# A change to a kernel

A Trainium2 kernel in raw Bass. Each change is traced through the code before it is run; then its result is given, and at the end why.

## The inputs

From the reference program:

~~~python
D_MODEL = 1024
BATCH = 1
SEQ = 1024
DEPTH = 2
DEC_BATCH = 8
DEC_SEQ = 1
PAST_LEN = 1024
PAGE_SIZE = 128
S5_WIDTH = D_MODEL // 2
S5_GROUP = 16
S5_GROUPS = S5_WIDTH // S5_GROUP
S5_STATE = 64
MLSTM_WIDTH = D_MODEL - S5_WIDTH
MLSTM_HEAD_DIM = 128
MLSTM_HEADS = MLSTM_WIDTH // MLSTM_HEAD_DIM
MLSTM_CHUNK = 64
ATT_HEAD_DIM = 128
ATT_HEADS = D_MODEL // ATT_HEAD_DIM
ATT_KV_HEADS = 2
ATT_GROUP = ATT_HEADS // ATT_KV_HEADS
ATT_WIDTH = ATT_HEADS * ATT_HEAD_DIM
IDX_HEADS = 8
IDX_DIM = 64
TOPK_MAX = 256
Q_BLOCK = 128
D_FF = 4 * D_MODEL
EPS = 1e-6
IN0_SIZES = (S5_WIDTH, MLSTM_WIDTH, MLSTM_WIDTH, MLSTM_WIDTH, MLSTM_WIDTH, MLSTM_HEADS, MLSTM_HEADS)
IN1_SIZES = (ATT_WIDTH, ATT_KV_HEADS * ATT_HEAD_DIM, ATT_KV_HEADS * ATT_HEAD_DIM, IDX_HEADS * IDX_DIM, IDX_DIM, IDX_HEADS)
IN0_WIDTH = sum(IN0_SIZES)
IN1_WIDTH = sum(IN1_SIZES)
kernel_name = "hybrid_s5_mlstm_dsa_decoder_step"
~~~

The reference program's inputs, by name, type and shape:

~~~text
x_prompt: float32 [1, 1024, 1024]
x_sample: float32 [8, 1, 1024]
state_s5_re: float32 [8, 32, 64]
state_s5_im: float32 [8, 32, 64]
state_mlstm_c: float32 [8, 4, 128, 128]
state_mlstm_n: float32 [8, 4, 128]
state_mlstm_m: float32 [8, 4]
cache_k: float32 [80, 128, 2, 128]
cache_v: float32 [80, 128, 2, 128]
cache_kidx: float32 [80, 128, 64]
page_table: int32 [8, 8]
norm_mix: float32 [2, 1024]
norm_mlp: float32 [2, 1024]
norm_final: float32 [1024]
w_in0: float32 [1024, 2568]
s5_lam_re: float32 [32, 64]
s5_lam_im: float32 [32, 64]
s5_log_dt: float32 [32]
s5_b_re: float32 [32, 64, 16]
s5_b_im: float32 [32, 64, 16]
s5_c_re: float32 [32, 16, 64]
s5_c_im: float32 [32, 16, 64]
s5_d: float32 [512]
w_glu: float32 [512, 512]
b_glu: float32 [512]
b_igate: float32 [4]
b_fgate: float32 [4]
w_out0: float32 [1024, 1024]
w_in1: float32 [1024, 2120]
w_out1: float32 [1024, 1024]
w_up: float32 [2, 1024, 4096]
w_down: float32 [2, 4096, 1024]
~~~

## The kernel

This version passes the check below. Parts that the changes do not touch are left out, as marked.

~~~python
import math
from contextlib import ExitStack
import concourse.bass as bass
import concourse.mybir as mybir
F32 = mybir.dt.float32
F32R = mybir.dt.float32r
I32 = mybir.dt.int32
ALU = mybir.AluOpType
ACT = mybir.ActivationFunctionType
AX_X = mybir.AxisListType.X
P = 128
D = 1024
KT = D // P
T = 1024
B = 8
N = T + B
CHUNKS = 3
CH = N // CHUNKS
TB = T // P
FF_GROUPS = 4
EPS = 1e-6
# ... lines 22 to 48 left out
        self.sem = ctx.enter_context(nc.semaphore(name))
        self.base = 0
    def at(self, n):
        return n + self.base
    def passed(self, n):
        self.base += n
class Tiles:
    pass
class Machine:
    def __init__(self, ctx, nc, ins, outs):
        self.nc, self.ctx = nc, ctx
        self.ins, self.outs = ins, outs
        def sb(name, shape, dt=F32):
            return ctx.enter_context(nc.sbuf_tensor(name, shape, dt))
        self.left, self.mixed, self.ahead, self.right = ExitStack(), ExitStack(), ExitStack(), ExitStack()
        self.layer = 0
        self.resid = sb("resid", [P, KT, N])
        self.inv_rms = sb("inv_rms", [P, N])
        self.mark = sb("mark", [P, 4])
        self.ident = sb("ident", [P, P])
        self.ones = sb("ones", [P, P])
        self.w_hi = sb("w_hi", [P, 2, KT, P])
        self.w_lo = sb("w_lo", [P, 2, KT, P])
        self.w_raw = sb("w_raw", [P, 2, KT, P])
        self.raw = [self.w_raw[:, slot] for slot in range(2)]
        self.vec_rows = sb("vec_rows", [48, P])
        self.vecs = sb("vecs", [P, 48])
        self.g_mix = [self.vecs[:, 0:8], self.vecs[:, 8:16]]
# ... lines 77 to 82 stand in the diff
            return Signal(ctx, nc, name)
        self.w_loaded0 = signal("w_loaded0")
        self.w_loaded1 = signal("w_loaded1")
        self.unit_done = signal("unit_done")
        self.set_free = signal("set_free")
        self.consts_set = signal("consts_set")
        self.norm_g = signal("norm_g")
        self.w_split = signal("w_split")
        self.lo_ready = signal("lo_ready")
        self.sq_used = signal("sq_used")
        self.mean_part = signal("mean_part")
        self.sq_done = signal("sq_done")
        self.ssq_done = signal("ssq_done")
        self.mean_set = signal("mean_set")
        self.inv_done = signal("inv_done")
# ... lines 98 to 101 left out
        self.evac_a = signal("evac_a")
        self.evac_b = signal("evac_b")
        self.pe_a = signal("pe_a")
        self.pe_b = signal("pe_b")
        self.pe_c = signal("pe_c")
        self.pe_d = signal("pe_d")
        self.pe_e = signal("pe_e")
        self.act_a = signal("act_a")
# ... lines 110 to 112 left out
        self.dve_a = signal("dve_a")
        self.dve_b = signal("dve_b")
# ... lines 115 to 142 left out
    def tile(self, stack, name, shape, side="left"):
        return stack.enter_context(self.nc.sbuf_tensor(f"{name}{self.layer}", shape, F32, side=side))
def place_wide(m, name="proj", rows=20):
    m.proj = m.tile(m.right, name, [P, rows, N], side="right")
def place_in(m, layer):
    m.left.close()
    m.right.close()
    m.layer = layer
    m.last_width = 36 if layer == 0 else IDIM + IH
    if layer == 0:
        m.gates = m.tile(m.right, "gates", [36, 1, N], side="right")
        m.x_hi = m.tile(m.left, "in_x_hi", [P, KT, N])
        m.x_lo = m.tile(m.left, "in_x_lo", [P, KT, N])
# ... lines 156 to 162 stand in the diff
    m.last_lo = m.tile(m.left, "in_last_lo", [P, KT, m.last_width])
    if layer == 0:
        m.last_raw = m.tile(m.left, "in_last_raw", [P, KT, m.last_width])
        m.ring = [m.tile(m.left, f"in_ring{slot}_", [P, N]) for slot in range(2)]
# ... lines 167 to 180 left out
def place_out(m):
# ... lines 182 to 186 left out
    m.x_hi = m.tile(m.left, "out_x_hi", [P, KT, N])
    m.x_lo = m.tile(m.left, "out_x_lo", [P, KT, N])
    m.relu = m.sq = [m.tile(m.left, f"relu_{slot}_", [P, N])[:] for slot in range(2)]
def place_mlp(m):
    m.h_hi, m.h_lo = m.x_hi, m.x_lo
    m.x_hi, m.x_lo = m.next_hi, m.next_lo
def token_cols(n):
    return slice(n * CH, (n + 1) * CH)
def phase_load_x(m):
    nc = m.nc
    place_wide(m, "x_rows")
# ... lines 198 to 217 stand in the diff
            nc.gpsimd.memset(m.ident[:], 0.0)
            nc.gpsimd.memset(m.ones[:], 1.0)
            nc.gpsimd.memset(m.eps[:], EPS)
# ... lines 221 to 236 stand in the diff
                last.then_inc(m.pe_a.sem, 1)
            pe.wait_ge(m.dma_c.sem, m.dma_c.at(16))
            for k in range(KT):
# ... lines 240 to 251 stand in the diff
                               ("norm_final", 40, 8)):
                src = m.ins[name]
                src = src.rearrange("l (k p) -> (l k) p", p=P) if len(src.shape) == 2 else src.rearrange("(k p) -> k p", p=P)
                act.dma_start(m.vec_rows[r:r + n, :], src).then_inc(m.norm_g.sem, 16)
            def squares(n, x, t):
                act.drain()
                return nc.scalar.activation(sq[0:n], x, ACT.Square, accum_out=ssq[0:n, t:t + 1])
            act.wait_ge(m.dve_b.sem, m.dve_b.at(1))
# ... lines 260 to 274 stand in the diff
            V.memset(m.inv_rms[:, 0:1], 0.0).then_inc(m.set_free.sem, 2)
            V.memset(m.inv_rms[:, 1:2], 0.0).then_inc(m.unit_done.sem, 2)
            V.memset(m.inv_rms[:, 2:3], 0.0).then_inc(m.w_split.sem, 2)
# ... lines 278 to 308 stand in the diff
    sp.wait_ge(m.w_split.sem, m.w_split.at(2 * j + slot - 1))
    sp.dma_start(m.raw[slot], src).then_inc(w_loaded.sem, 16)
# ... lines 311 to 314 left out
def split_unit(pool, m, slot, j):
    w_loaded = m.w_loaded1 if slot else m.w_loaded0
    pool.wait_ge(w_loaded.sem, w_loaded.at(16 * j + 16))
    pool.wait_ge(m.unit_done.sem, m.unit_done.at(2 * j + slot - 1))
    split(pool, m, m.raw[slot], m.w_hi[:, slot], m.w_lo[:, slot]).then_inc(m.w_split.sem, 1)
def split(pool, m, x, hi, lo):
    one = m.ones[:, 0:x.shape[2]].unsqueeze(1).to_broadcast(list(x.shape))
    m.nc.gpsimd.tensor_tensor(parts(hi), x, one, ALU.mult)
    pool.drain()
    return m.nc.gpsimd.tensor_tensor(parts(lo), x, hi, ALU.subtract)
# ... lines 325 to 330 left out
def unit_matmuls(pe, m, slot, j, x_hi, x_lo, ready=None):
    banks = [m.ps[3 * slot + c][:, 0:CH] for c in range(CHUNKS)]
    pe.wait_ge(m.w_split.sem, m.w_split.at(2 * j + slot + 1))
    pe.wait_ge(m.set_free.sem, m.set_free.at(2 * j + slot + 1))
    for k in range(KT):
        if ready:
            ready(k)
        last = product_parts(m.nc, banks, m.w_hi[:, slot, k, :], m.w_lo[:, slot, k, :], x_hi[:, k], x_lo[:, k],
                             k == 0, k == KT - 1)
    last.then_inc(m.unit_done.sem, 1)
# ... lines 341 to 345 left out
def scaled_tile(act, m, x_hi, gain, k):
    return m.nc.scalar.mul(parts(x_hi[:, k, :]), m.resid[:, k, :], gain[:, k:k + 1]).then_inc(m.tiles_ready.sem, 1)
def low_tile(dve, m, x_hi, x_lo, gain, k, before=0):
# ... lines 349 to 351 left out
def square_tile(act, m, k, before=0):
    if k >= 3:
        act.wait_ge(m.sq_used.sem, m.sq_used.at(before * (KT - 1) + k - 2))
    m.nc.scalar.activation(m.sq[k % 2] if k else m.inv_rms[:], m.resid[:, k, :], ACT.Square).then_inc(m.sq_done.sem, 1)
def add_square(dve, m, k, before=0):
    dve.wait_ge(m.sq_done.sem, m.sq_done.at(before * KT + k + 1))
    if k:
        dve.drain()
        m.nc.vector.tensor_tensor(m.inv_rms[:], m.inv_rms[:], m.sq[k % 2], ALU.add).then_inc(m.sq_used.sem, 1)
def norm_ready(pe, m):
    def ready(k):
# ... lines 363 to 365 left out
def last_tile_act(act, m, gain):
    scaled_tile(act, m, m.x_hi, gain, KT - 1)
    square_tile(act, m, KT - 1)
    act.wait_ge(m.mean_set.sem, m.mean_set.at(1))
    m.nc.scalar.activation(m.inv_rms[:], m.inv_rms[:], ACT.Sqrt).then_inc(m.inv_done.sem, 1)
def last_tile_dve(dve, m, gain):
    low_tile(dve, m, m.x_hi, m.x_lo, gain, KT - 1)
    add_square(dve, m, KT - 1)
    for c in range(CHUNKS):
        dve.wait_ge(m.ssq_done.sem, m.ssq_done.at(c + 1))
        ins = m.nc.vector.tensor_scalar(m.inv_rms[:, token_cols(c)], m.ps[6 + c % 2][:, 0:CH], 1.0 / D, EPS, ALU.mult, ALU.add)
        if c == 0:
            ins.then_inc(m.mean_part.sem, 1)
    dve.drain()
    m.nc.vector.reciprocal(m.inv_rms[:], m.inv_rms[:]).then_inc(m.mean_set.sem, 1)
    dve.wait_ge(m.inv_done.sem, m.inv_done.at(1))
def first_units(pe, m):
    nc = m.nc
    tile_ready = norm_ready(pe, m)
    def ready(k):
        if k == KT - 2:
            pe.wait_ge(m.sq_used.sem, m.sq_used.at(KT - 1))
            for c in range(CHUNKS):
                if c == 2:
                    pe.wait_ge(m.mean_part.sem, m.mean_part.at(1))
                nc.tensor.matmul(m.ps[6 + c % 2][:, 0:CH], m.ones[:], m.inv_rms[:, token_cols(c)], start=True, stop=True
                                 ).then_inc(m.ssq_done.sem, 1)
        tile_ready(k)
    unit_matmuls(pe, m, 0, 0, m.x_hi, m.x_lo, ready=ready)
# ... lines 395 to 407 left out
        self.at = 0
    def take(self, *shape, parts=P):
        n = math.prod(shape)
        ap = self.flat[0:parts, self.at:self.at + n]
        self.at += n
        assert self.at <= self.flat.shape[1], self.at
        names = "abcd"[:len(shape)]
        spec = " ".join(names)
        return ap if len(shape) == 1 else ap.rearrange(f"p ({spec}) -> p {spec}", **dict(zip(names[1:], shape[1:])))
# ... lines 417 to 425 left out
    at = a.at
# ... lines 427 to 464 left out
    at = {}
# ... lines 466 to 473 left out
    for b, slot in enumerate(((11, 6), (12, 1), (12, 6), (13, 3), (15, 5), (16, 0), (16, 4), (17, 1))):
        put(*slot, "swap_in", b)
    for b, slot in enumerate(((12, 3), (13, 0), (13, 5), (14, 0), (16, 2), (16, 7), (17, 4), (17, 7))):
        put(*slot, "swap_out", b)
    for i, slot in enumerate(((14, 4), (14, 6), (15, 0), (15, 1), (15, 2), (17, 2), (17, 5), (17, 6), (18, 1), (18, 4),
                              (18, 6))):
# ... lines 480 to 483 left out
    order = [("lam", 0), ("s0", 0)]
    for slot in sorted(at):
        order += at[slot]
    return at, order, {task: n for n, task in enumerate(order)}
def phase_in0(m):
    nc = m.nc
    w_in = m.ins["w_in0"].rearrange("(k p) n -> p k n", p=P)
# ... lines 491 to 494 left out
    units = 20
# ... lines 496 to 498 left out
    C1 = 6.28125
    C2 = TWO_PI - C1
# ... lines 501 to 506 stand in the diff
        eng.wait_ge(m.side_done.sem, m.side_done.at(side_no[task] + 1))
    def free(*task):
# ... lines 509 to 517 left out
    with nc.Block() as block:
        @block.gpsimd
        def _(pool):
# ... lines 521 to 527 left out
            pool.drain()
            nc.gpsimd.affine_select(out=s.swap, in_=s.swap, compare_op=ALU.not_equal, fill=1.0, base=GS,
                                    pattern=[[-1, P]], channel_multiplier=1)
# ... lines 531 to 537 stand in the diff
                split_unit(pool, m, u % 2, u // 2)
                if u == 13:
                    both_freed(pool, "m1", len(tri) - 1)
# ... lines 541 to 544 left out
        def _(sp):
            def load(u):
                load_unit(sp, m, u % 2, u // 2, w_in[:, :, u * P:u * P + P])
            def store(u):
                if u < 16:
                    sp.wait_ge(m.set_free.sem, m.set_free.at(u + 3))
                else:
# ... lines 552 to 557 stand in the diff
            sp.dma_start(s.dt, m.ins["s5_log_dt"].partition_broadcast(P)).then_inc(m.dma_a.sem, 16)
            for part, name in enumerate(("re", "im")):
                for half in (top, bot):
                    sp.dma_start(s.c_rows[:, part, :, half], m.ins["s5_c_" + name].rearrange("(t g) c s -> (g c) t s", t=4)
                                 ).then_inc(m.dma_b.sem, 16)
            for at, name in enumerate(("re", "im", "re")):
# ... lines 564 to 569 left out
            sp.dma_start(m.spill, m.resid[:]).then_inc(m.x_stored.sem, 16)
            sp.wait_ge(m.pool_a.sem, m.pool_a.at(1))
            with nc.allow_non_contiguous_dma("16 bytes a row"):
                sp.dma_start(wg[:, :, 0:4], w_in[:, :, 2560:2564]).then_inc(m.dma_d.sem, 16)
                sp.dma_start(wg[:, :, 32:36], w_in[:, :, 2564:2568]).then_inc(m.dma_d.sem, 16)
            load(2)
            load(3)
            for u in range(units):
                store(u)
                if u + 4 < units:
                    load(u + 4)
            for slot in range(2):
                load_unit(sp, m, slot, units // 2, w_out[:, :, slot * P:slot * P + P])
            for slot in range(2):
                sp.wait_ge(m.ring_out[slot].sem, m.ring_out[slot].at(16 * units // 2))
        @block.tensor
# ... lines 586 to 592 stand in the diff
                pe.wait_ge(m.dma_a.sem, m.dma_a.at(80))
                for part in range(2):
                    last = nc.tensor.transpose(bank("lam", 0)[:, G * part:G * part + G], s.lam_rows[:, part, :],
                                               m.ident[0:G, 0:G])
# ... lines 597 to 653 left out
            def final(_):
# ... lines 655 to 657 left out
                nc.tensor.transpose(out[0:G, 0:P], s.bp[:, :, NC], m.ident[:])
                for a in range(2):
                    last = nc.tensor.transpose(out[:, P + P * a:2 * P + P * a],
                                               s.sv[:, 4 * a:4 * a + 4, :].rearrange("p b g -> p (b g)"), m.ident[:])
# ... lines 662 to 668 stand in the diff
                def beside(step, u=u):
                    for kind, i in side_at.get((u, step), ()):
                        kinds[kind](i)
                unit_matmuls(pe, m, u % 2, u // 2, m.x_hi, m.x_lo, ready=beside)
            pe.wait_ge(m.pool_a.sem, m.pool_a.at(2))
            pe.wait_ge(m.set_free.sem, m.set_free.at(units + 1))
            for step in range(KT):
                last = product_parts(nc, [m.ps[chunk][0:36, 0:CH] for chunk in range(CHUNKS)], m.last_hi[:, step],
                                     m.last_lo[:, step], m.x_hi[:, step], m.x_lo[:, step], step == 0, step == KT - 1)
            last.then_inc(m.pe_a.sem, 1)
        @block.scalar
# ... lines 680 to 685 stand in the diff
            nc.scalar.activation(s.tmp[:, 0, :], s.tmp[:, 0, :], ACT.Exp).then_inc(m.act_b.sem, 1)
            act.wait_ge(m.dve_c.sem, m.dve_c.at(1))
# ... lines 688 to 699 left out
            def et(i):
                done(act, "et", i)
                nc.scalar.copy(s.et[:, quad(i)].rearrange("p g n -> p (g n)"), bank("et", i)).then_inc(free("et", i), 1)
# ... lines 703 to 735 left out
            def final(_):
# ... lines 737 to 739 left out
                nc.scalar.copy(fin[:, P:3 * P], out[:, P:3 * P]).then_inc(m.fin_set.sem, 1)
# ... lines 741 to 747 left out
            def gate(u):
                act.wait_ge(m.set_free.sem, m.set_free.at(u + 3))
                nc.scalar.activation(m.ring[u % 2][:], m.ring[u % 2][:], ACT.Sigmoid).then_inc(m.o_gated.sem, 1)
# ... lines 751 to 759 left out
            act.wait_ge(m.y_out.sem, m.y_out.at(16 * 2 * (SC + 1)))
            act.wait_ge(m.stored.sem, m.stored.at(64))
# ... lines 762 to 769 stand in the diff
                    dve.wait_ge(m.ring_out[u % 2].sem, m.ring_out[u % 2].at(16 * (u // 2)))
                out = m.ring[u % 2]
                for c in range(CHUNKS):
                    src, r, dst = m.ps[3 * (u % 2) + c][:, 0:CH], m.inv_rms[:, token_cols(c)], out[:, token_cols(c)]
# ... lines 774 to 1076 left out
    for slot, q in enumerate(m.side_free):
        q.passed(len([n for n in range(len(side_order) - 1) if n % 2 == slot]))
    for q in m.ring_out:
# ... lines 1080 to 1085 stand in the diff
    place_mixer(m)
    w_glu = m.wts[:].rearrange("p a b c -> p (a b c)").rearrange("p (k n) -> p k n", k=4)
    y = m.normed[:, 4:8, :]
    u = m.hidden[:, 0:4, :]
    x = Carver(m.resid[:])
    inner = x.take(4, N)
    gated = x.take(4, N)
    with nc.Block() as block:
        @block.sync
        def _(sp):
            for k in range(4):
                load = (m.dma_c, m.dma_d, m.dma_e, m.dma_f)[k]
                sp.dma_start(y[:, k], m.y_dram[k * P:(k + 1) * P]).then_inc(load.sem, 16)
                sp.dma_start(u[:, k], m.s5_dram[k * P:(k + 1) * P]).then_inc(load.sem, 16)
# ... lines 1100 to 1104 left out
        def _(dve):
            V = nc.vector
            for k in range(4):
                load = (m.dma_c, m.dma_d, m.dma_e, m.dma_f)[k]
                dve.wait_ge(load.sem, load.at(32))
# ... lines 1110 to 1152 left out
    for load in (m.dma_c, m.dma_d, m.dma_e, m.dma_f):
# ... lines 1154 to 1292 left out
def phase_ml_chunks(m):
# ... lines 1294 to 1299 left out
    with nc.Block() as block:
        @block.sync
        def _(sp):
            def stage(c, slot, first):
                if not first:
                    sp.wait_ge(m.dve_e.sem, m.dve_e.at(c - 1))
                load = m.dma_b if slot else m.dma_a
                sp.dma_start(s.stage[slot], m.ml_dram[:, :, bass.ds(c * MC, MC)]).then_inc(load.sem, 16)
# ... lines 1308 to 1318 left out
        def _(pe):
            def scores(c, slot, first):
                load = m.dma_b if slot else m.dma_a
                pe.wait_ge(load.sem, load.at((c - slot) * 8 + 16))
# ... lines 1323 to 1335 left out
            def combine(c, slot, first):
# ... lines 1337 to 1347 left out
                last.then_inc(m.pe_b.sem, 1)
            def turn(c):
# ... lines 1350 to 1352 left out
                last.then_inc(m.pe_c.sem, 1)
# ... lines 1354 to 1367 left out
            nc.tensor.transpose(ps_a[0:MH, 0:P], s.c_state[:, :, DH], m.ident[:]).then_inc(m.pe_d.sem, 1)
        @block.scalar
        def _(act):
            def chunk(c, first):
# ... lines 1372 to 1379 left out
                if not first:
                    act.wait_ge(m.pe_b.sem, m.pe_b.at(c))
# ... lines 1382 to 1387 left out
                act.wait_ge(m.pe_b.sem, m.pe_b.at(c + 1))
# ... lines 1389 to 1397 left out
            nc.scalar.copy(s.n_rows[0:MH, 0], ps_a[0:MH, 0:P]).then_inc(m.act_d.sem, 1)
# ... lines 1399 to 1407 left out
        def _(dve):
            V = nc.vector
            def chunk(c, slot, first):
                dve.wait_ge(m.pe_a.sem, m.pe_a.at(c + 1))
                dve.wait_ge(m.pool_a.sem, m.pool_a.at(c + 1))
                if not first:
                    dve.wait_ge(m.pe_b.sem, m.pe_b.at(c))
# ... lines 1415 to 1434 left out
                if not first:
                    dve.wait_ge(m.pe_c.sem, m.pe_c.at(c))
                V.tensor_tensor(s.h_tok, s.num[:, :, 0:DH], s.den[:, 0].unsqueeze(2).to_broadcast([P, MH, DH]),
                                ALU.mult).then_inc(m.dve_c.sem, 1)
                dve.wait_ge(m.pe_c.sem, m.pe_c.at(c + 1))
# ... lines 1440 to 1456 left out
def phase_ml_samples(m):
# ... lines 1458 to 1467 left out
    with nc.Block() as block:
        @block.sync
        def _(sp):
            sp.dma_start(s.n_rows[0:B * MH, 0], m.ins["state_mlstm_n"].rearrange("b h k -> (b h) k")).then_inc(m.dma_c.sem, 16)
            def load(b, slot, first):
                if not first:
                    sp.wait_ge(m.act_a.sem, m.act_a.at(b - 1))
                sem = m.dma_b if slot else m.dma_a
                sp.dma_start(c_old[slot], m.ins["state_mlstm_c"][bass.ds(b, 1)].rearrange("b h k v -> k (b h) v")
                             ).then_inc(sem.sem, 16)
# ... lines 1478 to 1518 left out
        def _(act):
# ... lines 1520 to 1534 left out
            act.wait_ge(m.pe_b.sem, m.pe_b.at(1))
            nc.scalar.copy(s.n_rows[0:B * MH, 1], m.ps[2][0:B * MH, 0:P]).then_inc(m.act_b.sem, 1)
        @block.vector
        def _(dve):
# ... lines 1539 to 1549 left out
            dve.wait_ge(m.pe_b.sem, m.pe_b.at(1))
# ... lines 1551 to 1558 left out
            def alone(b, slot):
                V.tensor_scalar(v_one[slot], v_tok, m.ident[0:B, bass.ds(b, 1)], None, ALU.mult).then_inc(m.dve_a.sem, 1)
            def update(b, slot, last_pair):
                dve.wait_ge(m.pe_c.sem, m.pe_c.at(b + 1))
# ... lines 1563 to 1593 left out
def phase_out(m, w_name, layer):
# ... lines 1595 to 1599 left out
    x_hi, x_lo = m.x_hi, m.x_lo
    with nc.Block() as block:
        @block.sync
        def _(sp):
            sp.dma_start(m.resid[:, 0:KT // 2], m.spill[:, 0:KT // 2]).then_inc(m.x_back.sem, 16)
            sp.dma_start(m.resid[:, KT // 2:], m.spill[:, KT // 2:]).then_inc(m.dma_a.sem, 16)
# ... lines 1606 to 1621 left out
        def _(act):
            for k in range(KT):
                nc.scalar.copy(parts(x_hi[:, k]), m.normed[:, k]).then_inc(m.tiles_ready.sem, 1)
# ... lines 1625 to 1653 left out
        last = nc.vector.tensor_tensor(x, m.ps[3 * slot + c][:, 0:CH], x, ALU.add)
    last.then_inc(m.set_free.sem, 1)
def phase_mlp(m, layer):
# ... lines 1657 to 1659 left out
    w_in = m.ins["w_in1"].rearrange("(k p) n -> p k n", p=P)
    per_group = 2 * KT
    units = FF_GROUPS * per_group
# ... lines 1663 to 1665 left out
    with nc.Block() as block:
# ... lines 1667 to 1717 left out
        def _(act):
            last_tile_act(act, m, m.g_mlp[layer])
            with act.Fori(0, FF_GROUPS * KT // 2) as i:
                for slot in range(2):
# ... lines 1722 to 1726 left out
                    nc.scalar.copy(parts(x), m.relu[slot]).then_inc(m.act_a.sem, 1)
# ... lines 1728 to 1783 left out
def phase_final(m):
# ... lines 1785 to 1789 left out
    sums, root = st[:, 0], st[:, 1]
# ... lines 1791 to 1796 left out
    with nc.Block() as block:
# ... lines 1798 to 1808 left out
        def _(pe):
# ... lines 1810 to 1825 left out
            last.then_inc(m.ssq_done.sem, 1)
# ... lines 1827 to 1829 left out
        def _(act):
            square_tile(act, m, KT - 1)
            nc.scalar.mul(m.resid[:, KT - 1, :], m.resid[:, KT - 1, :], m.g_final[:, KT - 1:KT]).then_inc(m.act_a.sem, 1)
            act.wait_ge(m.mean_set.sem, m.mean_set.at(1))
            nc.scalar.activation(root, root, ACT.Sqrt).then_inc(m.inv_done.sem, 1)
            act.wait_ge(m.inv_done.sem, m.inv_done.at(1))
            for t in range(n_out):
                act.wait_ge(m.pe_a.sem, m.pe_a.at(t + 1))
                nc.scalar.mul(y[0:rows(t), t, 0:512], halves(t)[0], root[0:rows(t), t:t + 1]).then_inc(m.act_b.sem, 1)
        @block.vector
        def _(dve):
# ... lines 1841 to 1844 left out
            dve.wait_ge(m.ssq_done.sem, m.ssq_done.at(1))
# ... lines 1846 to 1848 left out
            V.reciprocal(root, sums).then_inc(m.mean_set.sem, 1)
            dve.wait_ge(m.inv_done.sem, m.inv_done.at(1))
# ... lines 1851 to 1863 left out
Q_UNITS, KV_UNITS, QI_UNITS = 8, 4, 4
def score_width(i):
    return P * (i + 1)
def l1_tiles(m):
# ... lines 1868 to 1877 left out
    x = Carver(m.small[:])
# ... lines 1879 to 1882 left out
    s.table = x.take(B * PAGES, parts=1).bitcast(I32)
    s.q_s = x.take(B, AH)
    s.cand = x.take(TB)
# ... lines 1886 to 1891 stand in the diff
    s.need = x.take(TB)
    s.limit = x.take(TB)
# ... lines 1894 to 1897 left out
    s.same = x.take(B, PAGES, parts=SB)
    s.before = x.take(B, PAGES, parts=SB)
# ... lines 1900 to 1916 left out
def phase_in1(m):
    nc = m.nc
    w_in = m.ins["w_in1"].rearrange("(k p) n -> p k n", p=P)
    units = QI_UNITS
    M = IDIM + IH
    place_in(m, 1)
    with nc.Block() as block:
        @block.gpsimd
        def _(pool):
            split_unit(pool, m, 1, 0)
            pool.wait_ge(m.dma_a.sem, m.dma_a.at(16))
            split(pool, m, m.last_raw, m.last_hi[:], m.last_lo[:]).then_inc(m.pool_a.sem, 1)
# ... lines 1929 to 1931 left out
        def _(sp):
            sp.dma_start(m.last_raw, w_in[:, :, IN1_QI + units * P:IN1_QI + units * P + M]).then_inc(m.dma_a.sem, 16)
            for u in range(2, units):
                load_unit(sp, m, u % 2, u // 2, w_in[:, :, IN1_QI + u * P:IN1_QI + u * P + P])
            sp.dma_start(m.spill, m.resid[:]).then_inc(m.x_stored.sem, 16)
# ... lines 1937 to 1940 left out
        def _(pe):
# ... lines 1942 to 1945 left out
            pe.wait_ge(m.set_free.sem, m.set_free.at(units + 1))
# ... lines 1947 to 1972 left out
def phase_rows(m):
# ... lines 1974 to 1978 left out
    half = TB // 2
    with nc.Block() as block:
# ... lines 1981 to 2006 left out
        @block.gpsimd
        def _(pool):
# ... lines 2009 to 2014 stand in the diff
                nc.gpsimd.affine_select(out=s.score[i], in_=s.score[i], compare_op=ALU.is_ge, fill=NEG, base=P * i,
                                        pattern=[[-1, score_width(i)]], channel_multiplier=1)
            nc.gpsimd.affine_select(out=s.last_row, in_=s.last_row, compare_op=ALU.is_equal, fill=0.0, base=1 - PAGES,
                                    pattern=[[-PAGES, B]], channel_multiplier=1)
            nc.gpsimd.affine_select(out=s.same, in_=s.same, compare_op=ALU.is_ge, fill=0.0, base=0,
                                    pattern=[[-PAGES, B], [0, PAGES]], channel_multiplier=1)
            pool.drain()
            nc.gpsimd.affine_select(out=s.same, in_=s.same, compare_op=ALU.is_ge, fill=0.0, base=PAGES - 1,
# ... lines 2023 to 2037 left out
def phase_index(m):
# ... lines 2039 to 2046 left out
    with nc.Block() as block:
        @block.sync
        def _(sp):
            for b in range(B):
                if b >= 4:
                    sp.wait_ge(m.pe_c.sem, m.pe_c.at(b - 3))
# ... lines 2053 to 2057 left out
        def _(pe):
# ... lines 2059 to 2069 left out
            def weights_and_new():
                pe.wait_ge(m.dve_b.sem, m.dve_b.at(1))
                nc.tensor.matmul(turned[:, 0:SB], m.ones[0:IH, :], s.w_row.rearrange("p b h -> p (b h)"), start=True, stop=True)
                nc.tensor.matmul(turned[:, SB:2 * SB], m.ones[0:IDIM, :], s.qk_new.rearrange("p b h -> p (b h)"),
                                 start=True, stop=True).then_inc(m.pe_b.sem, 1)
            def turn_keys(b):
# ... lines 2076 to 2083 left out
                last.then_inc(m.pe_c.sem, 1)
# ... lines 2085 to 2100 left out
            nc.tensor.transpose(turned[0:SB, 0:PAGE], s.tok_score.rearrange("p b j -> p (b j)"), m.ident[:]
                                ).then_inc(m.pe_b.sem, 1)
# ... lines 2103 to 2114 left out
        def _(dve):
# ... lines 2116 to 2119 left out
            V.tensor_tensor(by_h(s.qk_new), by_h(s.qi_s[0:IDIM, :, 0]),
                            x[0:IDIM, KI, T:N].unsqueeze(1).to_broadcast([IDIM, IH, B]), ALU.mult).then_inc(m.dve_b.sem, 1)
            def weights_and_new():
                dve.wait_ge(m.pe_b.sem, m.pe_b.at(1))
# ... lines 2124 to 2138 left out
            def keep_keys(b):
                dve.wait_ge(m.pe_c.sem, m.pe_c.at(b + 1))
# ... lines 2141 to 2143 left out
            for n, (i, h) in enumerate(steps):
# ... lines 2145 to 2149 left out
                else:
                    ins = V.scalar_tensor_tensor(s.score[i], rect[n % 2][:, 0:w], s.w_tok[:, i, h:h + 1], s.score[i],
# ... lines 2152 to 2165 left out
            dve.wait_ge(m.pe_b.sem, m.pe_b.at(2))
            V.tensor_copy(s.page_score[:, 0:PAGE], turned[0:SB, 0:PAGE])
        @block.gpsimd
        def _(pool):
            for i in range(2, TB):
                pool.wait_ge(m.dve_a.sem, m.dve_a.at(IH * (i - 1)))
                diag = s.score[i][:, i * P:(i + 1) * P]
# ... lines 2173 to 2184 left out
def phase_topk(m):
# ... lines 2186 to 2200 left out
    x_hi, x_lo = m.x_hi, m.x_lo
# ... lines 2202 to 2208 left out
    w_in = m.ins["w_in1"].rearrange("(k p) n -> p k n", p=P)
    w_out = m.ins["w_out1"].rearrange("(k p) n -> p k n", p=P)
    units = Q_UNITS + KV_UNITS
# ... lines 2212 to 2220 left out
        at = 3 * (u % 2) if u < Q_UNITS else 0
# ... lines 2222 to 2227 left out
    with nc.Block() as block:
        @block.sync
        def _(sp):
            def load(u):
                load_unit(sp, m, u % 2, u // 2, w_in[:, :, u * P:u * P + P])
            def store(u):
                sp.wait_ge(m.set_free.sem, m.set_free.at(u + 3))
                sp.dma_start(m.q_dram[:, u], m.proj[:, u % 2]).then_inc(m.ring_out[u % 2].sem, 16)
            def load_keys(b):
                for j in range(PAGES):
                    page = sp.value_load(s.table[0:1, b * PAGES + j:b * PAGES + j + 1], min_val=0, max_val=n_pages - 1)
                    if j == 0 and b >= 2:
                        sp.wait_ge(m.pe_b.sem, m.pe_b.at(KVH * (b - 1)))
# ... lines 2241 to 2255 left out
            sp.wait_ge(m.unit_done.sem, m.unit_done.at(units))
# ... lines 2257 to 2267 left out
        def _(pe):
            def unit_step(n):
                u, k = n // KT, n % KT
                if k == 0:
                    pe.wait_ge(m.w_split.sem, m.w_split.at(u + 1))
# ... lines 2273 to 2277 left out
            def turn_keys(t):
# ... lines 2279 to 2288 left out
                last.then_inc(m.pe_b.sem, 1)
            def key_logits(t):
# ... lines 2291 to 2296 left out
                last.then_inc(m.pe_c.sem, 1)
            def rows(t):
                n = P if t < TB else B
                cols = slice(t * P, t * P + n)
                if t == 0:
                    pe.wait_ge(m.set_free.sem, m.set_free.at(units + 2))
# ... lines 2303 to 2320 left out
            t = BITS - first_turn
            n = unit_steps(BITS - 1).stop
# ... lines 2323 to 2340 stand in the diff
            while t < 2 * B - 1:
                t += 1
                next_keys()
            key_logits(2 * B - 1)
            pe.wait_ge(m.dve_d.sem, m.dve_d.at(1))
            nc.tensor.matmul(news[:, 0:SB], m.ones[:], s.new_logit.rearrange("p b h -> p (b h)"), start=True, stop=True
# ... lines 2347 to 2350 left out
        def _(act):
            def copy_keys(t):
                act.wait_ge(m.pe_b.sem, m.pe_b.at(t + 1))
                if t >= 2:
                    act.wait_ge(m.pe_c.sem, m.pe_c.at(t - 1))
# ... lines 2356 to 2376 left out
        def _(dve):
# ... lines 2378 to 2428 left out
            for step in range(BITS):
                k = BITS - 1 - step
                for mark, (i, x, n) in zip(marks, sets):
# ... lines 2432 to 2439 stand in the diff
                dve.wait_ge(m.act_a.sem, m.act_a.at(step + 1))
                V.tensor_tensor(s.keep[:, 1:TB], s.cnt[:, 1:TB], s.after[:, 1:TB], ALU.is_le)
# ... lines 2442 to 2444 left out
                ins = V.scalar_tensor_tensor(s.cand.bitcast(I32), s.keep, k, s.base, ALU.logical_shift_left, ALU.bitwise_or)
# ... lines 2446 to 2463 left out
            for i in by_act:
                V.tensor_tensor(s.tau[:, i:i + 1], s.cand[:, i:i + 1], s.after[:, i:i + 1], ALU.add)
# ... lines 2466 to 2468 left out
            for i, x, n in sets[1:3] + sets[0:1] + sets[3:]:
                w = x.shape[1]
# ... lines 2471 to 2477 stand in the diff
                        ins = V.tensor_tensor(s.new_logit[:, :, g * AG:(g + 1) * AG], s.q_s[:, :, g * AG:(g + 1) * AG],
                                              m.proj[:, KT1 + g, T:N].unsqueeze(2).to_broadcast([P, B, AG]), ALU.mult)
# ... lines 2480 to 2507 left out
            dve.wait_ge(m.pe_c.sem, m.pe_c.at(2 * B))
# ... lines 2509 to 2527 left out
def phase_attend(m):
# ... lines 2529 to 2544 left out
    with nc.Block() as block:
# ... lines 2546 to 2549 left out
        def _(pe):
# ... lines 2551 to 2564 left out
            def turn_probs(n):
# ... lines 2566 to 2574 left out
                last.then_inc(m.pe_b.sem, 1)
            def values(n):
# ... lines 2577 to 2585 left out
                last.then_inc(m.pe_c.sem, 1)
            def turn(n):
# ... lines 2588 to 2590 left out
                nc.tensor.transpose(ps_ot[:, 0:P], o_tok[n % 2], m.ident[:]).then_inc(m.pe_d.sem, 1)
# ... lines 2592 to 2603 left out
        def _(dve):
            V = nc.vector
            def mask(n):
# ... lines 2607 to 2610 left out
                if n >= 2:
                    dve.wait_ge(m.pe_b.sem, m.pe_b.at(n - 1))
# ... lines 2613 to 2616 left out
            def copy_t(n):
                i, h = heads[n]
                half = dve_blocks(i)
                dve.wait_ge(m.pe_b.sem, m.pe_b.at(n + 1))
                if n >= 2:
                    dve.wait_ge(m.pe_c.sem, m.pe_c.at(n - 1))
# ... lines 2623 to 2625 left out
            def norm(n):
                a = 4 * (n % 4)
                dve.wait_ge(m.pe_c.sem, m.pe_c.at(n + 1))
# ... lines 2629 to 2643 left out
        def _(act):
# ... lines 2645 to 2651 left out
            def copy_t(n):
                i, h = heads[n]
                half = dve_blocks(i)
                act.wait_ge(m.pe_b.sem, m.pe_b.at(n + 1))
                if n >= 2:
                    act.wait_ge(m.pe_c.sem, m.pe_c.at(n - 1))
                nc.scalar.copy(probs_t[n % 2][:, half:i + 1].rearrange("p a n -> p (a n)"), by_act[:, 0:(i + 1 - half) * P]
                               ).then_inc(m.act_b.sem, 1)
            def out(n):
                i, h = heads[n]
                act.wait_ge(m.pe_d.sem, m.pe_d.at(n + 1))
                nc.scalar.copy(m.normed[:, h, i * P:(i + 1) * P], ps_ot[:, 0:P]).then_inc(m.act_c.sem, 1)
# ... lines 2664 to 2677 left out
def phase_attend_samples(m):
# ... lines 2679 to 2686 left out
    small, o_bank = m.ps[0], m.ps[2]
# ... lines 2688 to 2695 left out
    with nc.Block() as block:
# ... lines 2697 to 2701 left out
        def _(dve):
# ... lines 2703 to 2707 left out
            V.tensor_scalar(s.top_d, m.ident[0:BH, 0:BH], s.top_t[:, 0:1], None, ALU.mult).then_inc(m.dve_a.sem, 1)
# ... lines 2709 to 2720 left out
            V.tensor_tensor(by_j, by_j, flat3(s.total).unsqueeze(1).to_broadcast([P, PAGES, BH]), ALU.mult).then_inc(m.dve_c.sem, 1)
# ... lines 2722 to 2728 left out
            dve.wait_ge(m.pe_b.sem, m.pe_b.at(B))
# ... lines 2730 to 2740 left out
        def _(pe):
            pe.wait_ge(m.dve_a.sem, m.dve_a.at(1))
            nc.tensor.transpose(small[0:BH, 0:P], flat3(s.top), m.ident[:]).then_inc(m.pe_a.sem, 1)
            pe.wait_ge(m.dve_a.sem, m.dve_a.at(2))
            nc.tensor.matmul(small[:, P:P + BH], m.ones[0:BH, :], s.top_d, start=True, stop=True).then_inc(m.pe_a.sem, 1)
            pe.wait_ge(m.dve_a.sem, m.dve_a.at(3))
            nc.tensor.matmul(small[:, P + BH:P + 2 * BH], m.ones[:], flat3(s.total), start=True, stop=True).then_inc(m.pe_a.sem, 1)
            pe.wait_ge(m.dve_c.sem, m.dve_c.at(1))
            for b in range(B):
# ... lines 2750 to 2755 left out
                last.then_inc(m.pe_b.sem, 1)
# ... lines 2757 to 2790 left out
def kernel(**inputs):
# ... lines 2792 to 2797 left out
    for name in _INS:
        a = _np.ascontiguousarray(inputs[name])
        arrays[f"in_{name}"] = a
        ins[name] = nc.dram_tensor(f"in_{name}", a.shape, _mybir.dt.from_np(a.dtype), kind="ExternalInput").ap()
# ... lines 2802 to 2806 left out
~~~

## The check

Each version is built for the chip and then run in the instruction-level simulator with its race detector on. The run must end, and the outputs must be finite and agree with the reference within bounds. A version can fail by a data race, a semaphore race, a deadlock, NaN or inf, wrong values, a read of memory that it has not written, or a refusal by the build. The simulator fills memory that was never written with NaN and refuses most reads of bytes that still belong to an earlier tile. The race detector takes semaphore waits and drains, with what follows from them, as order. Queue order serves between TensorE's matmuls and transposes, except in the row-tile case below; on another engine it does not order a compute instruction's write after an earlier compute instruction's read, whatever the distance. It also counts as data races, when nothing orders them, two engines on one PSUM bank and 32-partition quadrant, reads included; two matmuls from different row tiles of one tiling mode into one bank and quadrant; and two Pool instructions in which different Q7 cores both read or both write the same 16 partitions, the cores being counted from each operand's start partition. A wait on an engine's compute instruction covers its earlier compute instructions. Most reads of SBUF or PSUM bytes last written under another tensor's name are refused, padding included.

## Change 1, to the kernel above

~~~diff
--- before.py
+++ after.py
@@ -77,6 +77,7 @@
         self.g_mlp = [self.vecs[:, 16:24], self.vecs[:, 24:32]]
         self.s5_d, self.b_glu, self.g_final = self.vecs[:, 32:36], self.vecs[:, 36:40], self.vecs[:, 40:48]
         self.eps = sb("eps", [P, 1])
+        self.row_stat = sb("row_stat", [P, 2, TB + 1])
         self.ps_pair = [ctx.enter_context(nc.psum_tensor(f"ps{b}", [P, 1024], F32)) for b in range(4)]
         self.ps = [self.ps_pair[b // 2][:, (b % 2) * 512:(b % 2) * 512 + 512] for b in range(8)]
         def signal(name):
@@ -156,7 +157,7 @@
     else:
         place_wide(m, rows=IN1_ROWS)
         m.score = m.tile(m.right, "score", [P, 1, P * TB * (TB + 1) // 2], side="right")
-        m.small = m.tile(m.right, "small", [P, 1, 2100], side="right")
+        m.small = m.tile(m.right, "small", [P, 1, 2140], side="right")
         m.keys = m.tile(m.right, "keys", [P, 1, 6144], side="right")
         m.x_hi, m.x_lo = m.next_hi, m.next_lo
     m.last_hi = m.tile(m.left, "in_last_hi", [P, KT, m.last_width])
@@ -198,20 +199,17 @@
     x_tok = m.proj[:, 0:KT, 0:T]
     x_smp = m.proj[0:B, 8, 0:D]
     sq = m.proj[:, 9, 0:D]
-    diag = m.proj[:, 10, 0:T].rearrange("p (t n) -> p t n", t=TB)
-    diag_s = m.proj[0:B, 11, 0:B]
-    ssq = m.proj[:, 12, 0:TB + 1]
-    root = m.proj[:, 13, 0:TB + 1]
+    ssq = m.row_stat[:, 0]
     w_in = m.ins["w_in0"].rearrange("(k p) n -> p k n", p=P)
-    one = m.ones[:].unsqueeze(1).to_broadcast([P, KT, P])
     with nc.Block() as block:
         @block.sync
         def _(sp):
             src = m.ins["x_prompt"].rearrange("b (t p) f -> p (b t) f", p=P)
             for t in range(TB):
+                if t == TB - 2:
+                    sp.dma_start(m.raw[0], w_in[:, :, 0:P]).then_inc(m.w_loaded0.sem, 16)
                 sp.dma_start(x_tok[:, t, :], src[:, t, :]).then_inc(m.page_in[t].sem, 16)
             sp.dma_start(x_smp, m.ins["x_sample"].rearrange("b o f -> (b o) f")).then_inc(m.dma_c.sem, 16)
-            sp.dma_start(m.raw[0], w_in[:, :, 0:P]).then_inc(m.w_loaded0.sem, 16)
             sp.dma_start(m.raw[1], w_in[:, :, P:2 * P]).then_inc(m.w_loaded1.sem, 16)
         @block.gpsimd
         def _(pool):
@@ -221,16 +219,14 @@
             pool.drain()
             nc.gpsimd.affine_select(out=m.ident[:], in_=m.ident[:], compare_op=ALU.not_equal, fill=1.0,
                                     base=0, pattern=[[-1, P]], channel_multiplier=1).then_inc(m.consts_set.sem, 1)
-            for slot, w_loaded in enumerate((m.w_loaded0, m.w_loaded1)):
-                pool.wait_ge(w_loaded.sem, w_loaded.at(16))
-                split(pool, m, m.raw[slot], m.w_hi[:, slot], m.w_lo[:, slot]).then_inc(m.w_split.sem, 1)
+            pool.wait_ge(m.w_loaded0.sem, m.w_loaded0.at(16))
+            split(pool, m, m.raw[0], m.w_hi[:, 0], m.w_lo[:, 0]).then_inc(m.w_split.sem, 1)
         @block.tensor
         def _(pe):
             pe.wait_ge(m.consts_set.sem, m.consts_set.at(1))
             for t in range(TB):
                 pe.wait_ge(m.page_in[t].sem, m.page_in[t].at(16))
                 if t >= 3:
-                    pe.wait_ge(m.evac_a.sem, m.evac_a.at(t - 2))
                     pe.wait_ge(m.evac_b.sem, m.evac_b.at(t - 2))
                 for k in range(KT):
                     last = nc.tensor.transpose(m.ps_pair[t % 3][:, k * P:(k + 1) * P], x_tok[:, t, k * P:(k + 1) * P], m.ident[:])
@@ -240,12 +236,6 @@
                 last = nc.tensor.transpose(m.ps[6][:, k * B:(k + 1) * B], x_smp[:, k * P:(k + 1) * P], m.ident[0:B, 0:B])
             pe.wait_ge(m.norm_g.sem, m.norm_g.at(80))
             nc.tensor.transpose(m.ps[7][:, 0:48], m.vec_rows[:], m.ident[0:48, 0:48]).then_inc(m.pe_b.sem, 1)
-            pe.wait_ge(m.dve_a.sem, m.dve_a.at(1))
-            pe.wait_ge(m.evac_a.sem, m.evac_a.at(TB))
-            pe.wait_ge(m.evac_b.sem, m.evac_b.at(TB))
-            for t in range(TB):
-                nc.tensor.matmul(m.ps[t // 4][:, (t % 4) * P:(t % 4 + 1) * P], m.ones[:], diag[:, t], start=True, stop=True)
-            nc.tensor.matmul(m.ps[2][:, 0:B], m.ones[0:B, :], diag_s, start=True, stop=True).then_inc(m.pe_c.sem, 1)
         @block.scalar
         def _(act):
             for name, r, n in (("norm_mix", 0, 16), ("norm_mlp", 16, 16), ("s5_d", 32, 4), ("b_glu", 36, 4),
@@ -260,15 +250,8 @@
             for t in range(TB):
                 act.wait_ge(m.page_in[t].sem, m.page_in[t].at(16))
                 squares(P, x_tok[:, t, :], t)
-                act.wait_ge(m.pe_a.sem, m.pe_a.at(t + 1))
-                nc.scalar.copy(m.resid[:, 0:4, t * P:(t + 1) * P], m.ps[2 * (t % 3)][:].rearrange("p (k n) -> p k n", k=4)
-                               ).then_inc(m.evac_a.sem, 1)
             act.wait_ge(m.dma_c.sem, m.dma_c.at(16))
-            squares(B, x_smp, TB).then_inc(m.act_a.sem, 1)
-            act.wait_ge(m.mean_set.sem, m.mean_set.at(1))
-            nc.scalar.activation(root, root, ACT.Sqrt).then_inc(m.inv_done.sem, 1)
-            act.wait_ge(m.pe_c.sem, m.pe_c.at(1))
-            nc.scalar.copy(m.inv_rms[:, 0:512], m.ps[0][:])
+            squares(B, x_smp, TB)
         @block.vector
         def _(dve):
             V = nc.vector
@@ -278,31 +261,22 @@
             V.memset(ssq, 1.0).then_inc(m.dve_b.sem, 1)
             for t in range(TB):
                 dve.wait_ge(m.pe_a.sem, m.pe_a.at(t + 1))
-                V.tensor_copy(m.resid[:, 4:8, t * P:(t + 1) * P], m.ps[2 * (t % 3) + 1][:].rearrange("p (k n) -> p k n", k=4)
-                              ).then_inc(m.evac_b.sem, 1)
-            dve.wait_ge(m.act_a.sem, m.act_a.at(1))
-            V.tensor_scalar(root, ssq, 1.0 / D, EPS, ALU.mult, ALU.add)
-            V.drain()
-            V.reciprocal(root, root).then_inc(m.mean_set.sem, 1)
+                for half in range(2):
+                    last = V.tensor_copy(m.resid[:, 4 * half:4 * half + 4, t * P:(t + 1) * P],
+                                         m.ps[2 * (t % 3) + half][:].rearrange("p (k n) -> p k n", k=4))
+                last.then_inc(m.evac_b.sem, 1)
             dve.wait_ge(m.pe_b.sem, m.pe_b.at(1))
             V.tensor_copy(m.resid[:, :, T:N], m.ps[6][:, 0:KT * B].rearrange("p (k n) -> p k n", k=KT))
             V.tensor_copy(m.vecs[:], m.ps[7][:, 0:48])
-            dve.wait_ge(m.inv_done.sem, m.inv_done.at(1))
-            V.tensor_tensor(diag, m.ident[:].unsqueeze(1).to_broadcast([P, TB, P]),
-                            root[:, 0:TB].unsqueeze(2).to_broadcast([P, TB, P]), ALU.mult)
-            V.tensor_scalar(diag_s, m.ident[0:B, 0:B], root[0:B, TB:TB + 1], None, ALU.mult).then_inc(m.dve_a.sem, 1)
-            dve.wait_ge(m.pe_c.sem, m.pe_c.at(1))
-            V.tensor_copy(m.inv_rms[:, 512:T], m.ps[1][:])
-            V.tensor_copy(m.inv_rms[:, T:N], m.ps[2][:, 0:B])
     m.unit_done.passed(2)
     m.w_split.passed(2)
     m.norm_g.passed(80)
     m.dma_c.passed(16)
     for q in m.page_in:
         q.passed(16)
-    for q in (m.consts_set, m.pe_b, m.pe_c, m.act_a, m.mean_set, m.inv_done, m.dve_a, m.dve_b):
+    for q in (m.consts_set, m.pe_b, m.dve_b):
         q.passed(1)
-    for q in (m.pe_a, m.evac_a, m.evac_b):
+    for q in (m.pe_a, m.evac_b):
         q.passed(TB)
 def load_unit(sp, m, slot, j, src):
     w_loaded = m.w_loaded1 if slot else m.w_loaded0
@@ -501,6 +475,9 @@
     rnd = 12582912.0
     top, bot = slice(0, GS), slice(GS, P)
     fin = s.spare[:, 0:3 * P]
+    ssq, root = m.row_stat[:, 0], m.row_stat[:, 1]
+    diag = m.ring[1][:, 0:T].rearrange("p (t n) -> p t n", t=TB)
+    diag_s = m.ring[1][0:B, T:N]
     def bank(*task):
         return m.ps[6 + side_no[task] % 2]
     def done(eng, *task):
@@ -531,7 +508,7 @@
             pool.drain()
             nc.gpsimd.affine_select(out=s.swap, in_=s.swap, compare_op=ALU.not_equal, fill=1.0, base=-GS,
                                     pattern=[[-1, P]], channel_multiplier=1).then_inc(m.pool_b.sem, 1)
-            for u in range(2, units + 1):
+            for u in range(1, units + 1):
                 if u == 2:
                     pool.wait_ge(m.dma_d.sem, m.dma_d.at(32))
                     split(pool, m, wg, m.last_hi[:], m.last_lo[:]).then_inc(m.pool_a.sem, 1)
@@ -552,6 +529,7 @@
                     sp.wait_ge(m.o_gated.sem, m.o_gated.at(u - 15))
                 dst = m.s5_dram[u * P:(u + 1) * P] if u < 4 else m.ml_dram[:, u - 4]
                 sp.dma_start(dst, m.ring[u % 2][:]).then_inc(m.ring_out[u % 2].sem, 16)
+            load(1)
             for half in (top, bot):
                 sp.dma_start(s.lam_rows[:, 0, half], m.ins["s5_lam_re"]).then_inc(m.dma_a.sem, 16)
                 sp.dma_start(s.lam_rows[:, 1, half], m.ins["s5_lam_im"]).then_inc(m.dma_a.sem, 16)
@@ -586,7 +564,9 @@
         def _(pe):
             def begin(*task):
                 n = side_no[task]
-                if n >= 2:
+                if n < 2:
+                    pe.wait_ge(m.evac_a.sem, m.evac_a.at(2))
+                else:
                     freed(pe, n - 2)
             def lam():
                 begin("lam", 0)
@@ -662,7 +642,15 @@
                 last.then_inc(m.side_done.sem, 1)
             kinds = {"c": c, "et": et, "k": k, "m1": m1, "swap_in": swap_in, "swap_out": swap_out, "y": y, "fin": final}
             unit_matmuls(pe, m, 0, 0, m.x_hi, m.x_lo, ready=norm_ready(pe, m))
-            unit_matmuls(pe, m, 1, 0, m.x_hi, m.x_lo)
+            pe.wait_ge(m.ssq_done.sem, m.ssq_done.at(1))
+            for t in range(TB):
+                last = nc.tensor.matmul(m.ps[6 + t // 4][:, (t % 4) * P:(t % 4 + 1) * P], m.ones[:], diag[:, t], start=True, stop=True)
+            last.then_inc(m.mean_part.sem, 1)
+            def sample_roots(k):
+                if k == 3:
+                    pe.wait_ge(m.evac_a.sem, m.evac_a.at(1))
+                    nc.tensor.matmul(m.ps[6][:, 0:B], m.ones[0:B, :], diag_s, start=True, stop=True).then_inc(m.mean_part.sem, 1)
+            unit_matmuls(pe, m, 1, 0, m.x_hi, m.x_lo, ready=sample_roots)
             lam()
             s0()
             for u in range(2, units):
@@ -680,6 +668,8 @@
         def _(act):
             for k in range(KT):
                 scaled_tile(act, m, m.x_hi, m.g_mix[0], k)
+            act.wait_ge(m.mean_set.sem, m.mean_set.at(1))
+            nc.scalar.activation(root, root, ACT.Sqrt).then_inc(m.inv_done.sem, 1)
             act.wait_ge(m.dma_a.sem, m.dma_a.at(80))
             nc.scalar.activation(s.dt, s.dt, ACT.Exp).then_inc(m.act_a.sem, 1)
             act.wait_ge(m.dve_b.sem, m.dve_b.at(1))
@@ -762,8 +752,21 @@
         @block.vector
         def _(dve):
             V = nc.vector
+            V.tensor_scalar(root, ssq, 1.0 / D, EPS, ALU.mult, ALU.add)
+            V.drain()
+            V.reciprocal(root, root).then_inc(m.mean_set.sem, 1)
             for k in range(KT):
                 low_tile(dve, m, m.x_hi, m.x_lo, m.g_mix[0], k)
+            dve.wait_ge(m.inv_done.sem, m.inv_done.at(1))
+            V.tensor_tensor(diag, m.ident[:].unsqueeze(1).to_broadcast([P, TB, P]),
+                            root[:, 0:TB].unsqueeze(2).to_broadcast([P, TB, P]), ALU.mult)
+            V.tensor_scalar(diag_s, m.ident[0:B, 0:B], root[0:B, TB:TB + 1], None, ALU.mult).then_inc(m.ssq_done.sem, 1)
+            dve.wait_ge(m.mean_part.sem, m.mean_part.at(1))
+            V.tensor_copy(m.inv_rms[:, 0:512], m.ps[6][:])
+            V.tensor_copy(m.inv_rms[:, 512:T], m.ps[7][:]).then_inc(m.evac_a.sem, 1)
+            dve.wait_ge(m.mean_part.sem, m.mean_part.at(2))
+            V.tensor_copy(m.inv_rms[:, T:N], m.ps[6][:, 0:B]).then_inc(m.evac_a.sem, 1)
+            V.drain()
             def evac(u):
                 dve.wait_ge(m.unit_done.sem, m.unit_done.at(u + 1))
                 if u >= 2:
@@ -1080,6 +1083,10 @@
         q.passed(16 * units // 2)
     m.tiles_ready.passed(KT)
     m.lo_ready.passed(KT)
+    m.evac_a.passed(2)
+    m.mean_part.passed(2)
+    for q in (m.mean_set, m.inv_done, m.ssq_done):
+        q.passed(1)
     units_passed(m, units)
 def phase_s5_glu(m):
     nc = m.nc
@@ -1886,6 +1893,7 @@
     s.cnt = x.take(TB)
     s.base = x.take(TB).bitcast(I32)
     s.keep = x.take(TB).bitcast(I32)
+    s.next_bit = x.take(32).bitcast(I32)
     s.sign = x.take(TB)
     s.after = x.take(TB)
     s.tau = x.take(TB)
@@ -2009,6 +2017,8 @@
             for i in range(2):
                 nc.gpsimd.memset(s.score[i], 0.0)
             nc.gpsimd.memset(s.last_row, 1.0)
+            for k in range(30):
+                nc.gpsimd.memset(s.next_bit[:, k:k + 1], (3 << k) >> 1)
             nc.gpsimd.memset(s.same, 1.0)
             pool.drain()
             for i in range(2):
@@ -2323,18 +2333,18 @@
             def next_keys():
                 key_logits(t - 1)
                 turn_keys(t)
-            next_keys()
             for n in range(n, KT * (units - 1)):
                 unit_step(n)
+            next_keys()
             pe.wait_ge(m.dve_b.sem, m.dve_b.at(BITS + 2))
             nc.tensor.matmul(counts[0:SB, 0:1], group, s.cnt[0:SB, 0:1], start=True, stop=True)
             nc.tensor.matmul(counts[0:SB, 1:2], s.before.rearrange("p b j -> p (b j)"), s.cnt[0:SB, 1:2],
                              start=True, stop=True).then_inc(m.pe_a.sem, 1)
             for k in range(KT):
-                if k % 2 == 0:
-                    t += 1
-                    next_keys()
                 unit_step(KT * (units - 1) + k)
+            for _ in range(2):
+                t += 1
+                next_keys()
             pe.wait_ge(m.dve_e.sem, m.dve_e.at(1))
             nc.tensor.transpose(news[:, SB:2 * SB], s.page_score[:, 0:PAGE], m.ident[0:SB, 0:SB])
             nc.tensor.matmul(news[:, 2 * SB:2 * SB + B], m.ones[0:SB, :], s.last_val, start=True, stop=True)
@@ -2432,8 +2442,7 @@
                     if i not in by_act:
                         count(i, mark, x, n)
                 if step >= 1:
-                    clear, bit = ~(1 << k), (1 << (k - 1) if k else 0)
-                    V.tensor_scalar(s.base, s.cand.bitcast(I32), clear, bit, ALU.bitwise_and, ALU.bitwise_or)
+                    V.tensor_tensor(s.base, s.cand.bitcast(I32), s.next_bit[:, k:k + 1].to_broadcast([P, TB]), ALU.bitwise_xor)
                 if step in ended:
                     evict(ended[step])
                 V.drain()
@@ -2471,7 +2480,7 @@
                 if i == 0:
                     for u in range(max(ended.values()) + 1, units - 1):
                         evict(u)
-                if i == 5:
+                if i == 6:
                     evict(units - 1)
                     V.drain()
                     for g in range(KVH):
~~~

### Trace

1. The diff, in order.
- Init: new `row_stat` [P, 2, 9].
- `place_in`: `small` grows from 2100 to 2140.
- `phase_load_x`: `diag`, `diag_s` and `root` go and `ssq` moves to `row_stat`. The `raw[0]` load moves before page 6. The `raw[1]` load is an unchanged line.
- Pool there splits slot 0 only. PE loses the `evac_a` wait and the diag matmuls. ACT loses its copies, Sqrt and `inv_rms` copy. DVE copies both halves. The `passed` lists shrink.
- `phase_in0`: `diag` and `diag_s` sit in `ring[1]`. Pool splits from unit 1. SP gains `load(1)`. `begin` waits on `evac_a`. PE gains diag matmuls into banks 6 and 7. ACT gains Sqrt. DVE gains the root work and the copies into `inv_rms`. New `passed` lines follow.
- `l1_tiles`: `next_bit`, 32 words. `phase_rows`: 30 memsets.
- `phase_topk`: key turns move on PE, an XOR replaces AND/OR, and `evict(units - 1)` moves to i == 6.

2. `row_stat` is 18 words per partition, 72 bytes. `small` gains 40 words, of which `next_bit` takes 32. Growth is small; no sum is made here.

3. `ssq` is set by `V.memset(ssq, 1.0)` with `dve_b`, for which ACT waits. ACT then accumulates columns 0..8. DVE reads them only after the Block ends, and the end of Block is not printed, so that ordering rests on unseen code that also carries `resid` between phases. `root` is written by `tensor_scalar`, drained, inverted in place with `mean_set`, rooted by ACT after `mean_set.at(1)`, and read by DVE after `inv_done.at(1)`. The chain closes.

4. Load-phase banks: for t >= 3 PE waits `evac_b.at(t - 2)`. DVE now increments after both halves, so both banks of the pair are free: t=3 waits 1, t=7 waits 5. That covers the removed `evac_a` wait.

5. Root matmuls: does `diag` in `ring[1]` collide with unit 1's evacuation? `diag` and `diag_s` are written before `ssq_done`, and PE waits `ssq_done.at(1)`. Blocks t=0..3 go to bank 6 and t=4..7 to bank 7. DVE copies after `mean_part.at(1)` and raises `evac_a` to 1. At k=3 of unit 1, PE waits for that, writes bank 6 columns 0..7 and raises `mean_part` to 2. DVE's `evac(1)` waits for `unit_done`, which is raised by a later matmul, so the ring is free by then. `begin` for side tasks 0 and 1 waits `evac_a.at(2)`, which frees banks 6 and 7. No cycle: DVE's copies need only earlier PE work. The `passed` values (2, 2, 1, 1, 1) match the increments.

6. Weight slot 1: who loads `raw[1]` for unit 1? In `phase_load_x` this line stays:
`sp.dma_start(m.raw[1], w_in[:, :, P:2 * P]).then_inc(m.w_loaded1.sem, 16)`.
In `phase_in0` SP now starts with `load(1)`, which is `load_unit(sp, m, 1, 0, w_in[:, :, P:2 * P])`. It is a second DMA into the same `raw[1]` on the same semaphore.

7. Is the second DMA ordered after the first? `load_unit` waits `w_split.at(2 * j + slot - 1)` = `at(0)`. DVE's `V.memset(m.inv_rms[:, 2:3], 0.0).then_inc(m.w_split.sem, 2)` gives 2, and `m.w_split.passed(2)` puts `at(0)` at 2. So this wait is met by the memset alone and says nothing about the first DMA. The former wait on `w_loaded1` sat in the Pool loop over both slots. The new Pool code waits only `w_loaded0.at(16)`, so no printed line in the load phase waits for `w_loaded1`. The Trainium skill's DMA page says two DMAs on the same queue are not ordered, and that only the full semaphore count, waited on before the second is issued, orders them. Two writes of `raw[1]` are therefore unordered. Equal bytes do not remove the race.

8. Could an unseen drain at the end of the Block save this? Suppose the first DMA had landed. Then `w_loaded1` is at 16 before `load(1)` is issued. Pool's `split_unit(pool, m, 1, 0)` waits `w_loaded1.at(16)`, already met by the first DMA, and `unit_done.at(0)`, met by the initial increment of 2. Pool reads `raw[1]` while the second DMA writes it: a read-write race with no wait between.

9. Later trips: `load(3)` waits `w_split.at(2)`, unit 1's split. Unit 3's split waits `w_loaded1.at(32)`, which the two unit-1 loads already bring about, so Pool can read `raw[1]` while unit 3 lands. The same happens for each odd unit up to 19, where the wait is one load short. No printed `passed` takes up the extra 16. The count is also ambiguous if both DMAs are in flight: the 16 at unit 1 may be made of parts of both, which the skill's DMA page warns about when two DMAs share one semaphore. That is a semaphore race on the same object.

10. Slot 0: one load in the load phase, one split there, `w_split` at 3. `load(2)` waits `at(1)` = 3. This slot closes.

11. `next_bit`: at step k the trial `cand` holds bit k set, since `base` sets bit k - 1 for the next trial. XOR with `(3 << k) >> 1` clears bit k and sets bit k - 1. For k=0 the constant is 1, which only clears bit 0. Each constant is three times a power of two (or 1), exact in fp32, and the largest is 805306368, below 2^31. The words are written in `phase_rows` under `small`, ahead of `phase_topk`. The step 0 start is left out.

12. `phase_topk` reorder: the key turns shift after the projection steps. Their semaphores count in the same order (t rises by one each call, three calls in all). The lines deciding the eviction at i == 6 are left out, so no verdict is drawn there.

13. Weighing: the doubled load of `raw[1]` is certain on every schedule. It first appears as two unordered DMA writes to one buffer, or, if an end-of-Block wait orders those, as Pool's read of `raw[1]` against the second DMA's write. The ambiguous count on `w_loaded1` is the rival report, but its wait comes in Pool after the constant-building work, while `load(1)` is SP's first instruction of the phase. A data race on `raw[1]` at the start of `phase_in0` is the forecast.

Verdict before the run: it fails with a data race (chance of passing: 4 in 100).

### Result

The version failed with a data race.

~~~text
RaceCondition: Single-core race (core 0)
WRITE(w_raw) without proper synchronization with prior op WRITE(w_raw) that updates w_loaded1 to 16, but this WRITE only waited on w_loaded1 >= 0. Both are SDMA packets (numbered per (queue, engine) ring, over the whole run, in the order their producers registered them): prior is packets on HWDGE queue of SP (qSPDynamicHW) engines 0,1,2,3,4,5,6,7,8,9,10,11,12,13,14,15 (#10 on engine 0); current is packets on HWDGE queue of SP (qSPDynamicHW) engines 0,1,2,3,4,5,6,7,8,9,10,11,12,13,14,15 (#11 on engine 0): same ring (engine 0), but no packet from #10 up to (not including) #11 carries DMB or WB,  [cut]
Prior Instruction I-62 :  SP DMACopy out=[dt.float32@w_raw_set+1024:[[2048, 128], [128, 8], [1, 128]]] in=[dt.float32@in_w_in0_set+128:[[2568, 128], [328704, 8], [1, 128]]] queue=qSPDynamicHW mode=Copy oob_is_err=True cce_op=AluOpType.bypass single_packet=False ant_dge_precooked=True  update:S[w_loaded1]+=16
Current Instruction I-380 :  SP DMACopy wait:S[w_split]>=2 out=[dt.float32@w_raw_set+1024:[[2048, 128], [128, 8], [1, 128]]] in=[dt.float32@in_w_in0_set+128:[[2568, 128], [328704, 8], [1, 128]]] queue=qSPDynamicHW mode=Copy oob_is_err=True cce_op=AluOpType.bypass single_packet=False ant_dge_precooked=True  update:S[w_loaded1]+=16
~~~

## Trying a fix

Step 7 found this fault: I-62 is the load phase's `raw[1]` load, which raises `w_loaded1` to 16, and I-380 is `load(1)`, waiting only for `w_split` >= 2. One load must remain; dropping the leftover one keeps every changed line. The ring sentence is cut.

~~~diff
--- before.py
+++ after.py
@@ -211,5 +211,4 @@
                 sp.dma_start(x_tok[:, t, :], src[:, t, :]).then_inc(m.page_in[t].sem, 16)
             sp.dma_start(x_smp, m.ins["x_sample"].rearrange("b o f -> (b o) f")).then_inc(m.dma_c.sem, 16)
-            sp.dma_start(m.raw[1], w_in[:, :, P:2 * P]).then_inc(m.w_loaded1.sem, 16)
         @block.gpsimd
         def _(pool):
~~~

Unit 1 is now loaded once, by `load(1)`. Its 16 on `w_loaded1` is what Pool's split awaits, and `load(3)` follows that split through `w_split.at(2)`, so every odd unit's count fits again. No total changes. The remaining risk is a fault hidden behind this early stop, most likely in the reordered `phase_topk`, whose deciding lines are partly left out; a pass is likelier than that. Chance of passing: 87 in 100.

The patched version passed the check.

The run confirms that one load of unit 1 suffices in the simulator; the patched version was not run on a chip. The patch cures the fault, adds no order, and gives up only the load's earlier issue in the load phase. "No total changes" holds of the printed `passed` lines but not of the semaphore: without the patch `w_loaded1` would end 16 higher. The forecast's worry over `phase_topk` rested on left-out lines; no fault showed there.

## Why change 1 failed

The deciding rule is on the Trainium skill's DMA page: sharing an engine or queue does not order a DMA's write after an earlier DMA's write. A wait on the first one's full count, met before the second is issued, directly or through work that the issuer then waits for, orders them. Before the change the load phase held unit 1's only load, Pool waited there for its full count before the split, and the slot's next load waited for that split.

On a chip the two writes carry equal bytes, so that pair alone is harmless. But with one extra 16, the wait for unit 3 at `at(32)` can pass before `load(3)` lands, and Pool may split stale weights, so a chip run could be harmed (not run).

The trace in hindsight. Steps 6 and 7 decided it. One aside is false: step 12's "three calls in all" counts only the changed lines, which held five before, and leaves out the calls of `next_keys()` in the printed `while t < 2 * B - 1` loop that make up the rest. It did not bear on the verdict. The first result settles step 8's doubt: nothing at the end of the Block orders the two writes for the checker. Steps 3 and 8 leaned on the unprinted end of Block, and step 12 on left-out lines. The patched version lacks step 9's short counts, since the extra 16 is gone.

To carry over. When a load or its split moves from one phase to the next, check that the old issue is gone, or is waited for and counted. Check too that each semaphore wait still counts the transfer whose bytes it guards, and that any increment it does not count is ordered after the wait or after the increments that it counts.
